# A change to a kernel

A Trainium2 kernel in raw Bass for eight cores. Each change is traced through the code before it is run; then its result is given, and at the end why.

## The inputs

From the reference program:

~~~python
D_MODEL = 1024
BATCH = 1
SEQ = 1024
DEPTH = 2
N_MIXERS = 2
N_FNET = (DEPTH + 1) // 2
N_RWKV = DEPTH // 2
FNET_GROUPS = 4
FNET_GROUP_DIM = D_MODEL // FNET_GROUPS
HEAD_DIM = 64
N_HEADS = D_MODEL // HEAD_DIM
N_DIR = 2
R_DECAY = max(32, int(round(1.8 * D_MODEL ** 0.5 / 32)) * 32)
R_AAA = max(32, int(round(1.8 * D_MODEL ** 0.5 / 32)) * 32)
R_GATE = max(32, int(round(0.6 * D_MODEL ** 0.8 / 32)) * 32)
D_FF = 256 * ((8 * D_MODEL // 3 + 255) // 256)
CONV_WIDTH = 3
RMS_EPS = 1e-6
GN_EPS = 64e-5
L2_EPS = 1e-12
kernel_name = 'hybrid_fnet_rwkv7_encoder'
_drawn_inputs = setup_inputs
def setup_inputs(seed: int = 0) -> dict:
    key = jax.random.key(seed)
    ks = iter(jax.random.split(key, 32))
    nrm = lambda shape, scale: jax.random.normal(next(ks), shape, jnp.float32) * scale
    uni = lambda shape, lo, hi: jax.random.uniform(next(ks), shape, jnp.float32, lo, hi)
    d = D_MODEL
    return {
        'x': nrm((BATCH, SEQ, d), 1.0),
        'norm_mix_g': 1.0 + nrm((DEPTH, d), 0.05),
        'norm_ffn_g': 1.0 + nrm((DEPTH, d), 0.05),
        'norm_final_g': 1.0 + nrm((d,), 0.05),
        'fnet_w_o': nrm((N_FNET, d, d), d ** -0.5),
        'fnet_b_o': nrm((N_FNET, d), 0.01),
        'rwkv_mu': uni((N_RWKV, 2, 6, d), 0.0, 0.5),
        'rwkv_w_rkv': nrm((N_RWKV, 3, d, d), d ** -0.5),
        'rwkv_w0': uni((N_RWKV, N_DIR, d), -6.0, -1.0),
        'rwkv_w1': nrm((N_RWKV, N_DIR, d, R_DECAY), d ** -0.5),
        'rwkv_w2': nrm((N_RWKV, N_DIR, R_DECAY, d), 0.1 * R_DECAY ** -0.5),
        'rwkv_a0': nrm((N_RWKV, N_DIR, d), 0.1),
        'rwkv_a1': nrm((N_RWKV, N_DIR, d, R_AAA), d ** -0.5),
        'rwkv_a2': nrm((N_RWKV, N_DIR, R_AAA, d), R_AAA ** -0.5),
        'rwkv_g1': nrm((N_RWKV, d, R_GATE), d ** -0.5),
        'rwkv_g2': nrm((N_RWKV, R_GATE, d), R_GATE ** -0.5),
        'rwkv_k_k': 0.85 + nrm((N_RWKV, d), 0.05),
        'rwkv_k_a': 1.0 + nrm((N_RWKV, d), 0.05),
        'rwkv_r_k': nrm((N_RWKV, N_HEADS, HEAD_DIM), 0.1),
        'rwkv_ln_w': 1.0 + nrm((N_RWKV, d), 0.05),
        'rwkv_ln_b': nrm((N_RWKV, d), 0.01),
        'rwkv_w_o': nrm((N_RWKV, d, d), d ** -0.5),
        'ffn_w_in': nrm((DEPTH, d, 2 * D_FF), d ** -0.5),
        'ffn_conv_w': nrm((DEPTH, CONV_WIDTH, 2 * D_FF), CONV_WIDTH ** -0.5),
        'ffn_conv_b': nrm((DEPTH, 2 * D_FF), 0.01),
        'ffn_w_out': nrm((DEPTH, D_FF, d), D_FF ** -0.5),
    }
def setup_inputs(seed=0):
    import zlib
    import numpy as np
    out = dict(_drawn_inputs(seed))
    spreads = {}
    factors = {'fnet_b_o': 4.031,
     'rwkv_w1': 8.0,
     'rwkv_w2': 8.0,
     'rwkv_a0': 3.952,
     'rwkv_ln_w': 2.882,
     'rwkv_ln_b': 21.933,
     'ffn_conv_b': 5.827}
    for name, (base, spread) in spreads.items():
        noise = np.random.default_rng([zlib.crc32(name.encode()), seed]).standard_normal(out[name].shape)
        drawn = base * np.exp(spread * noise) if base else spread * noise
        out[name] = jnp.asarray(drawn.astype(out[name].dtype))
    for name, factor in factors.items():
        out[name] = (out[name] * factor).astype(out[name].dtype)
    return out
~~~

## The kernel

This version passes the check below. Parts that the changes do not touch are left out, as marked.

~~~python
from contextlib import ExitStack
import numpy as np
import concourse.bass as bass
from concourse import mybir
F32 = mybir.dt.float32
F32R = mybir.dt.float32r
I32 = mybir.dt.int32
ALU = mybir.AluOpType
ACT = mybir.ActivationFunctionType
AX = mybir.AxisListType
P = 128
D = 1024
S = 1024
KT = D // P
HALF = 512
GROUPS = 4
# ... lines 17 to 22 left out
HD = 64
NZ = 2
CH = 64
NCH = S // CH
# ... lines 27 to 52 left out
    def sb(self, name, shape, dt=F32):
        return self.stack.enter_context(self.nc.sbuf_tensor(f"{self.stage}_{name}", shape, dt))
    def ps(self, name, shape, dt=F32):
# ... lines 56 to 58 left out
def after(eng, sem, count):
    if not (isinstance(count, int) and count <= 0):
        eng.wait_ge(sem, count)
# ... lines 62 to 68 left out
    for dst, src in ahead:
        sp.dma_start(dst, src).then_inc(done, 16)
    sp.wait_ge(done, 16 * len(ahead))
def identity(pool, idn, done, count):
    pool.memset(idn[:, :], 0.0).then_inc(done, 1)
    pool.wait_ge(done, count + 1)
    pool.affine_select(out=idn[:, :], in_=idn[:, :], compare_op=ALU.not_equal, fill=1.0, base=0, pattern=[[-1, P]],
                       channel_multiplier=1).then_inc(done, 1)
# ... lines 77 to 94 left out
def fnet(nc, sems, io, h, x_hi, x_lo, rstd, ahead):
# ... lines 96 to 107 left out
    te, to = ([h[:, 2 * u + i, :].rearrange("p (g d) -> p g d", g=GROUPS) for u in range(2)] for i in range(2))
# ... lines 109 to 116 left out
    with Buffers(nc, "fn", sems) as b:
# ... lines 118 to 140 left out
        ps = b.ps("ps", [P, 8, HALF])
# ... lines 142 to 156 left out
        with nc.Block() as block:
# ... lines 158 to 221 left out
            def _(act):
# ... lines 223 to 260 left out
                def spread(n):
                    u = n % 2
                    act.wait_ge(s["wf"], 2 * n + 2)
                    after(act, s["pe_n"], n - 1)
                    act.copy(w_hi[u], wf[u]).then_inc(s["w_hi"], 1)
# ... lines 266 to 418 left out
            def _(pe):
# ... lines 420 to 478 left out
                small = ps[:, 7, 0:2 * GROUPS].rearrange("p (g n) -> p g n", g=GROUPS)
# ... lines 480 to 483 left out
                small = ps[:, 7, 2 * GROUPS:2 * GROUPS + 2]
# ... lines 485 to 832 left out
def mix_project(nc, sems, old_sems, put_sems, io, scr, fetch, kall, h, rstd, w_hi, w_lo, w, gain, mu, pick, spare):
# ... lines 834 to 840 left out
    with Buffers(nc, "mp", sems) as b:
# ... lines 842 to 854 left out
        ps = b.ps("ps", [P, 8, HALF])
# ... lines 856 to 899 left out
        left, turns, stored = {}, {}, {}
# ... lines 901 to 1136 left out
OWN = CH * 2
BLOCKS = S // OWN
NPOS = NCH - OWN // CH
# ... lines 1140 to 1142 left out
def states(nc, sems, old_sems, put_sems, io, scr, fetch, keys, first, k_o, hn_o, wide_h, v_o, hid_o, r_o, g_o, early_tile, pc_o,
           edge):
    NB, LEN = CH // 16, NPOS * CH
    NTB = LEN // P
    BP = 2 * NB * NPOS
    HL, HH = slice(0, HD), slice(HD, P)
    half = (HL, HH)
    NPAIR = NPOS // 2
# ... lines 1151 to 1164 left out
    with Buffers(nc, "st", sems) as b:
# ... lines 1166 to 1169 left out
        kk, sq, inv, sg, ag, ep = (once[:, int(bounds[n]):int(bounds[n + 1])] for n in range(6))
# ... lines 1171 to 1195 left out
        LF, DI = ([early_tile[:, n * LEN:(n + 1) * LEN].rearrange("p (n t) -> p n t", t=CH), b.sb(f"{name}1", [P, NPOS, CH])]
# ... lines 1197 to 1202 left out
        M, Y2, Y0 = (mid_[:, n * LEN:(n + 1) * LEN].rearrange("p (n t) -> p n t", t=CH) for n in range(3))
        BT = b.sb("BT", [P, NPOS, HD])
        sub, tri, prod = (b.sb(n, [BP, 16, 16]) for n in ("sub", "tri", "prod"))
# ... lines 1206 to 1223 left out
        pm = b.ps("pm", [P, 2, 8, CH])
# ... lines 1225 to 1277 left out
        MEM_FIRST, MEM_DONE = 7, 33
# ... lines 1279 to 1316 left out
        with nc.Block() as block:
            @block.sync
            def _(sp):
# ... lines 1320 to 1326 left out
                def load_receptance(n):
# ... lines 1328 to 1331 left out
                    for tile_, dst, k, c in pieces(n):
                        src = io["w_rkv"][0, k.start * P:k.stop * P, tile_ * P + c.start:tile_ * P + c.stop]
                        sp.dma_start(dst, src.rearrange("(k p) n -> p k n", p=P)).then_inc(s_w0[tile_], 16)
                def send_blocks(t):
                    q = t % 2
                    sp.wait_ge(s["gd"], taken["L", t, 1][1])
                    for hh in range(2):
                        for k in range(NB):
                            p0 = HD * hh + 16 * k
# ... lines 1341 to 1346 left out
                def return_blocks(t):
# ... lines 1348 to 1353 left out
                    for hh in range(2):
                        for k in range(NB):
                            p0 = HD * hh + 16 * k
# ... lines 1357 to 1387 left out
            def _(pool):
                done = [0]
                def ordered(make):
                    after(pool, s["mem"], done[0])
                    make().then_inc(s["mem"], 1)
                    done[0] += 1
# ... lines 1394 to 1398 left out
                ordered(lambda: pool.affine_select(out=idn[:, :], in_=idn[:, :], compare_op=ALU.not_equal, fill=1.0, base=0,
                                                   pattern=[[-1, P]], channel_multiplier=1))
# ... lines 1401 to 1408 left out
                ordered(lambda: pool.affine_select(out=tri[:, :, :], in_=tri[:, :, :], compare_op=ALU.not_equal, fill=1.0,
                                                   base=0, pattern=[[-1, 16], [1, 16]], channel_multiplier=0))
                for hh in range(2):
                    eye = one[half[hh], hh, :]
                    ordered(lambda eye=eye: pool.affine_select(out=eye, in_=eye, compare_op=ALU.not_equal, fill=1.0, base=0,
                                                               pattern=[[-1, HD]], channel_multiplier=1))
                    up, lw = upper[half[hh], :], lower[half[hh], :]
                    of = off[half[hh], :].rearrange("p (a b) -> p a b", b=16)
                    ordered(lambda up=up: pool.affine_select(out=up, in_=up, compare_op=ALU.is_ge, fill=0.0, base=-1,
                                                             pattern=[[1, CH]], channel_multiplier=-1))
                    ordered(lambda lw=lw: pool.affine_select(out=lw, in_=lw, compare_op=ALU.is_ge, fill=0.0, base=-1,
                                                             pattern=[[-1, CH]], channel_multiplier=1))
                    ordered(lambda of=of: pool.affine_select(out=of, in_=of, compare_op=ALU.is_ge, fill=0.0, base=-1,
                                                             pattern=[[16, NB], [0, 16]], channel_multiplier=-1))
# ... lines 1423 to 1427 left out
                ordered(lambda: pool.affine_select(out=flip[:, :], in_=flip[:, :], compare_op=ALU.not_equal, fill=1.0, base=1 - P,
                                                   pattern=[[1, P]], channel_multiplier=1))
# ... lines 1430 to 1443 left out
                def values(t):
# ... lines 1445 to 1449 left out
                    src = scr["vrow"][0:LEN, t * P:(t + 1) * P].rearrange("(n s) (h i) -> s n h i", s=CH, h=2)
# ... lines 1451 to 1488 left out
            def _(act):
# ... lines 1490 to 1526 left out
                def own_hidden():
                    act.wait_ge(s["flip"], 1)
                    for g in range(2):
                        act.copy(v_back[:, g * HALF:(g + 1) * HALF],
                                 pm[:, g, :, :].rearrange("p c t -> p (c t)")).then_inc(s["vr"], 1)
# ... lines 1532 to 1562 left out
                def own_keys():
                    act.wait_ge(s_own_key, 16 * EDGE)
                    tail = kg[:, EDGE - 1, :].rearrange("p (k t) -> p k t", t=CH)
                    for dst, k0, k1 in ((k_o, 0, KT), (hid_o, KT, KT + 2)):
                        for c, src in edges(kg, 1, k0, k1):
                            act.copy(dst[:, :, c], src).then_inc(s["own"], 1)
                        act.copy(dst[:, :, WIN - 1:WIN], tail[:, k0:k1, CH - 1:CH]).then_inc(s["own"], 1)
                def body(i, early, mid, late, linked):
                    t = i + 2
                    def steps(*places):
                        for n in places if linked else ():
                            carry(i - 1, n)
                            if i == KT and n == 12:
                                act.wait_ge(s["gate"], 1)
                                for dst, src in taken_out(g_o, g_bank):
                                    act.copy(dst, src).then_inc(s["end"], 1)
                    if i == -1:
                        act.wait_ge(s["mem"], MEM_DONE)
# ... lines 1581 to 1607 left out
                    if early:
                        act.wait_ge(s["dve"], V_N * t + V_NORM)
                        after(act, s["dve"], V_N * (t - 1) + V_K)
                        act.copy(inv[:, :].rearrange("p (k h d) -> p k h d", h=2, d=HD),
                                 norm[:, :, :].unsqueeze(3).to_broadcast([P, NTB, 2, HD])).then_inc(s["act"], 1)
# ... lines 1613 to 1656 left out
            def _(dve):
# ... lines 1658 to 1669 left out
                dve.wait_ge(s["mem"], MEM_FIRST)
# ... lines 1671 to 1675 left out
                def take(kind, t, g):
                    at = place[kind, t, g]
                    dve.wait_ge(s["gram"], at + 1)
                    src = pg[:, at % 2, 0:NPAIR, :]
                    if kind == "L":
                        after(dve, s["merge"], M_N * (t - 2) + m_place["M", 1] + 1)
                        dve.tensor_tensor(pairs(LF[t % 2][:, :, :])[:, :, g, :], src,
                                          upper[:, :].unsqueeze(1).to_broadcast([P, NPAIR, CH]), ALU.mult).then_inc(s["gd"], 1)
                    else:
                        after(dve, s["merge"], M_N * t)
                        dve.tensor_tensor(slots(AR)[:, :, 1 + g, :], src,
                                          lower[:, :].unsqueeze(1).to_broadcast([P, NPAIR, CH]), ALU.mult).then_inc(s["gd"], 1)
                def substitute(t, rows):
                    if 1 in rows:
                        dve.wait_ge(s["rd"], 16 * t + 16)
                        after(dve, s["iw"], 16 * t)
                    for r in rows:
                        after(dve, s["sub"], 30 * t + 2 * (r - 1))
                        dve.tensor_tensor(prod[:, 0:r, 0:r], tri[:, 0:r, 0:r].rearrange("p s j -> p j s"),
                                          sub[:, 0:r, r:r + 1].rearrange("p s o -> p o s").to_broadcast([BP, r, r]),
                                          ALU.mult).then_inc(s["sub"], 1)
                        dve.wait_ge(s["sub"], 30 * t + 2 * r - 1)
                        dve.tensor_reduce(tri[:, r, 0:r], prod[:, 0:r, 0:r], AX.X, ALU.add).then_inc(s["sub"], 1)
                    if 15 in rows:
                        dve.wait_ge(s["sub"], 30 * t + 30)
                        dve.sem_inc(s["inv"], 1)
                def add(kind, dst, i, g):
                    at = m_place[kind, g]
                    dve.wait_ge(s["merge"], M_N * i + at + 1)
                    dve.tensor_tensor(dst[:, UNITS[g], :], pm[:, at % 2, 0:size(UNITS[g]), :], Y0[:, UNITS[g], :],
                                      ALU.add).then_inc(s["md"], 1)
                def operator(i, n):
                    g, odd = n // 2, n % 2
                    at = m_place["O", n]
                    dve.wait_ge(s["merge"], M_N * i + at + 1)
                    after(dve, s["link"], NPOS * (i - 1))
                    shape = [P, size(PAIRED[g]), 2, HD]
                    dve.tensor_tensor(ops[i % 2][:, odd::2, :, :][:, PAIRED[g]], pairs(pm[:, at % 2, 0:size(UNITS[g]), :]),
                                      one[:, :, :].unsqueeze(1).to_broadcast(shape), ALU.add).then_inc(s["md"], 1)
# ... lines 1715 to 1753 left out
                def own_inputs():
# ... lines 1755 to 1759 left out
                    for c, src in edges(hg, 2, 0, KT):
                        dve.tensor_copy(wide_h[:, :, c], src).then_inc(s["wide"], 1)
# ... lines 1762 to 1797 left out
                def own_bk(z):
# ... lines 1799 to 1801 left out
                    dve.wait_ge(s["merge"], M_N * (KT - 1))
# ... lines 1803 to 1820 left out
                def own_bonus():
# ... lines 1822 to 1826 left out
                    dve.wait_ge(s["we"], NZ)
# ... lines 1828 to 1845 left out
                def body(i, early, mid, late, linked):
# ... lines 1847 to 1850 left out
                    if i == -1:
                        dve.wait_ge(s["mem"], MEM_DONE)
# ... lines 1853 to 1896 left out
            def _(pe):
                pe.wait_ge(s["mem"], MEM_FIRST)
# ... lines 1899 to 1910 left out
                def within(kind, t, g):
# ... lines 1912 to 1925 left out
                    mm.then_inc(s["gram"], 1)
                def merge(t, *kinds):
                    lf, di, x = LF[t % 2], DI[t % 2], abk[t % 2]
                    factors = {"M": (lf, di), "Y0": (di, BT), "Y1": (M, Y0), "Y2": (M, Y1), "Y3": (M, Y2)}
                    needs = {"M": (), "Y0": (), "Y1": ("M", "Y0"), "Y2": ("Y1",), "Y3": ("Y2",), "O": ("Y3",)}
                    for at, (kind, g) in enumerate(merges):
                        if kind not in kinds:
                            continue
                        gg = g // 2 if kind == "O" else g
                        sem, value = m_taken[merges[at - 2]]
                        after(pe, s[sem], per_tile[sem] * (t if at >= 2 else t - 1) + value if at >= 2 or t else 0)
                        for need in needs[kind]:
                            sem, value = m_taken[need, gg]
                            pe.wait_ge(s[sem], per_tile[sem] * t + value)
                        if kind == "M":
                            pe.wait_ge(s["f"], t + 1)
                            pe.wait_ge(s["ir"], 128 * t + 128)
                        if kind == "Y0":
                            pe.wait_ge(s["ga"], taken["B", t, 1][1])
                        if kind == "O":
                            pe.wait_ge(s["gd"], taken["R", t, 1][1])
                        for n in range(size(UNITS[gg])):
                            j = UNITS[gg].start + n
                            if kind == "O":
                                h = half[g % 2]
                                for a in range(2):
                                    pe.matmul(pm[half[a], at % 2, n, :], AR[h, j, a, :], Y3[h, j, :], start=n == 0, stop=False)
                                continue
                            for h in half:
                                mm = pe.matmul(pm[h, at % 2, n, :], factors[kind][0][h, j, :], factors[kind][1][h, j, :],
                                               start=True, stop=True)
                        for j in range(UNITS[gg].start, UNITS[gg].stop) if kind == "O" else ():
                            hh, c = j % 2, j - j % 2 + g % 2
                            mm = pe.matmul(pm[half[1 - hh], at % 2, j - UNITS[gg].start, :], x[:, 2, c, :], one[:, hh, :], start=False,
                                           stop=j + 2 >= UNITS[gg].stop)
                        mm.then_inc(s["merge"], 1)
# ... lines 1962 to 1978 left out
                def own_hidden():
                    pe.wait_ge(s["v"], 3)
                    pe.wait_ge(s["mem"], MEM_DONE)
# ... lines 1982 to 2003 left out
                def own_norm():
                    pe.wait_ge(s["mem"], MEM_DONE)
# ... lines 2006 to 2048 left out
                def body(i, early, mid, late, linked):
                    t = i + 2
                    left = iter(range(NPOS))
# ... lines 2052 to 2143 left out
def own_output(nc, sems, io, y_o, before, last, edge, bonus, g_o, h_o, h2, n2, ahead):
    (ask, step_in, br, kv) = edge
    HL, HH = slice(0, HD), slice(HD, P)
    with Buffers(nc, "oo", sems) as b:
# ... lines 2148 to 2158 left out
        pm = b.ps("pm", [P, KT, 256])
# ... lines 2160 to 2177 left out
        with nc.Block() as block:
# ... lines 2179 to 2222 left out
            def _(act):
# ... lines 2224 to 2227 left out
                act.activation(sd[:, :, :], pm[:, :, 0:WIN], ACT.Sqrt, bias=eps[:, 0:1]).then_inc(s_a, 1)
# ... lines 2229 to 2267 left out
def own_feed_forward(nc, sems, io, out, out_stored, h2, n2, w, wo, c, gain):
    RW = FF_RING
    in_view = io["ffn_in"][1].rearrange("(k p) n -> p k n", p=P)
    with Buffers(nc, "of", sems) as b:
# ... lines 2272 to 2296 left out
        with nc.Block() as block:
# ... lines 2298 to 2311 left out
            def _(pool):
# ... lines 2313 to 2315 left out
                pool.affine_select(out=idn[:, :], in_=idn[:, :], compare_op=ALU.not_equal, fill=1.0, base=0,
                                   pattern=[[-1, P]], channel_multiplier=1).then_inc(s_mem, 1)
# ... lines 2318 to 2349 left out
            def _(act):
                def spread(i):
                    after(act, s_wo[i % RW], 16 * (i // RW))
                    after(act, s_dn, i - 1)
                    act.copy(wo_hi[i % 2][:, :, :], wo[i % RW][:, :, :]).then_inc(s_whi, 1)
# ... lines 2355 to 2411 left out
                    f = slice(hf * HALF, (hf + 1) * HALF)
                    dve.scalar_tensor_tensor(y[:, f], dn[:, hf, :], stat[:, 2:3], gain[:, f], ALU.mult, ALU.mult).then_inc(s_n, 1)
                dve.wait_ge(s_n, 3)
                dve.sem_inc(s_n, 1)
def recurrence(nc, sems, old_sems, scr, pc, first, St, spare, G, BK, ask, y_o, before):
    NP = NZ * KT
    NCH = OWN // CH
    NB = CH // 16
    G, BK = ([t[:, n] for n in range(OWN // CH)] for t in (G, BK))
    with Buffers(nc, "wkv", sems) as b:
        SV = [b.sb(f"SV{i}", [P, NP, 2, HD]) for i in range(2)]
# ... lines 2423 to 2437 stand in the diff
        off = b.sb("off", [P, CH])
        pg = b.ps("pg", [P, 2, 4, P])
        pm = b.ps("pm", [P, 2, 8, CH])
        pq = b.ps("pq", [P, 2, 8, CH])
# ... lines 2442 to 2456 stand in the diff
                def load(n, q):
                    after(sp, s["pe_x"], 2 * n - 2)
                    after(sp, s["pe_y"], 2 * n - 2)
                    after(sp, s["pe_s"], 2 * n - 2)
                    after(sp, s["tr"], 4 * n - 4)
                    for hh in range(2):
# ... lines 2463 to 2496 stand in the diff
                def ordered(make):
                    after(pool, s["mem"], done[0])
                    make().then_inc(s["mem"], 1)
                    done[0] += 1
                ordered(lambda: pool.memset(mask[:, :, :], 1.0))
                for hh in range(2):
                    for f in range(2):
                        mk = mask[HD * hh:HD * hh + HD, f, :]
                        ordered(lambda mk=mk, f=f: pool.affine_select(
                            out=mk, in_=mk, compare_op=ALU.is_ge, fill=0.0, base=f - 1, pattern=[[1, CH]],
                            channel_multiplier=-1))
# ... lines 2508 to 2524 stand in the diff
                        ordered(lambda hh=hh, q=q: pool.memset(LR[q][other[hh], :, 1 + hh, :], 0.0))
                pool.wait_ge(s["mem"], MEM_DONE)
                for n in range(NCH):
                    q = n % 2
                    pool.wait_ge(s[f"vt{q}"], 64 * (n // 2) + 64)
                    for hh in range(2):
                        after(pool, s["vc"], 2 * n + hh)
                        pool.tensor_copy(UV[q][other[hh], :, hh, :], SV[q][other[hh], :, hh, :]).then_inc(s["vc"], 1)
                pool.wait_ge(s["vc"], 2 * NCH)
                for n in range(NCH):
                    pool.wait_ge(s["tri"], 16 * n + 16)
                    after(pool, s["f"], n)
                    after(pool, s["pe_m"], 2 * n)
                    pool.tensor_tensor(F[:, :, :], LR[n % 2][:, :, 0, :], off[:, :].unsqueeze(1).to_broadcast([P, NP, CH]),
# ... lines 2539 to 2541 left out
            def _(pe):
                def gram(n, q):
                    for u in range(4):
                        bank = pairs_of_banks[u % 2]
                        after(pe, s["tri"], 16 * n + 4 * u - 4)
                        for k in range(4):
                            for hh in range(2):
                                mm = pe.matmul(bank[hh][:, k * P:(k + 1) * P], BK[q][half[hh], 4 * u + k, :, :],
                                               G[q][half[hh], 4 * u + k, hh, :, :], start=True, stop=True)
                                if k == 3:
                                    mm.then_inc(s["gram"], 1)
                def turn(n, q):
                    for u, bank in enumerate((py, pm)):
                        after(pe, s["bt"], 4 * n + 2 * u - 2)
                        for k in range(8):
                            for hh in range(2):
                                mm = pe.transpose(bank[:, hh, k, :],
                                                  BK[q][half[hh], 8 * u + k, :, :].rearrange("p f t -> p (f t)"),
                                                  idn[half[hh], half[hh]])
                                if k == 7:
                                    mm.then_inc(s["tr"], 1)
                def small(out, lhs, rhs):
                    for k in range(8):
                        for hh in range(2):
# ... lines 2566 to 2576 stand in the diff
                    after(pe, s["sv"], 4 * n)
                    pe.wait_ge(s["in"], 3)
                    for g in range(2):
                        after(pe, s["sum"], 2 * n + g - 1)
                        for k in range(8):
                            for hh in range(2):
                                j = 8 * g + k
# ... lines 2584 to 2598 stand in the diff
                            for hh in range(2):
                                j = 8 * g + k
                                mm = pe.matmul(pq[half[hh], g, k, :], BT[q][:, j, hh, :], UV[q][:, j, hh, :],
                                               start=True, stop=True)
                        mm.then_inc(s["pe_s"], 1)
                    for g in range(2):
                        after(pe, s["y"], 2 * n + g - 1)
                        pe.wait_ge(s["bt"], 4 * NCH)
                        for k in range(8):
                            j = 8 * g + k
                            for hh in range(2):
                                pe.matmul(py[half[hh], g, k, :], SV[q][:, j, hh, :], G[q][:, j, hh, 1, :], start=True,
                                          stop=False)
                            for hh in range(2):
                                mm = pe.matmul(py[half[hh], g, k, :], UV[q][:, j, hh, :], LR[q][:, j, 1 + hh, :],
                                               start=False, stop=True)
                        mm.then_inc(s["pe_y"], 1)
                for n in range(NCH):
                    gram(n, n % 2)
                    pe.wait_ge(s["mem"], MEM_IDN)
                    turn(n, n % 2)
                pe.wait_ge(s["tri"], 16 * NCH)
                for j in range(NP):
                    for h in half:
                        mm = pe.matmul(pg[h, 0, 0, j:j + 1], first[h, j, :], ask[h, j // KT, j % KT:j % KT + 1], start=True,
# ... lines 2624 to 2631 stand in the diff
                def turned(n, q):
                    for g in range(4):
                        hh, j0 = g % 2, 8 * (g // 2)
                        act.wait_ge(s["tr"], 4 * n + g + 1)
                        after(act, s["pe_s"], 2 * n - 2)
                        act.copy(BT[q][:, j0:j0 + 8, hh, :], (py, pm)[g // 2][:, hh, :, :]).then_inc(s["bt"], 1)
                def merged(n):
# ... lines 2639 to 2646 stand in the diff
                        act.wait_ge(s["pe_x"], 2 * n + g + 1)
                        act.copy(X[:, gs, :], pq[:, g, :, :]).then_inc(s["x"], 1)
# ... lines 2649 to 2656 stand in the diff
                        after(act, s["pe_y"], 2 * n)
                        for hh in range(2):
                            act.copy(SV[1 - q][half[hh], gs, hh, :], St[half[hh], gs, :]).then_inc(s["sv"], 1)
                    for g in range(2):
                        gs = slice(8 * g, 8 * g + 8)
                        act.wait_ge(s["pe_y"], 2 * n + g + 1)
                        act.copy(y_o[:, n, gs, :], py[:, g, :, :]).then_inc(s["y"], 1)
                for hh in range(2):
# ... lines 2665 to 2674 stand in the diff
                def triangles(n, q, some):
                    for g in some:
                        hh, j0 = g % 2, 4 * (g // 2)
                        dve.wait_ge(s["gram"], 8 * n + g + 1)
                        bank = pairs_of_banks[g // 2 % 2][hh]
                        for part, dst in ((other[hh], G[q][other[hh], j0:j0 + 4, hh, :, :]),
                                          (half[hh], LR[q][half[hh], j0:j0 + 4, 0:2 + hh:1 + hh, :])):
                            mk = mask[part, :, :].unsqueeze(1).to_broadcast([HD, 4, 2, CH])
# ... lines 2683 to 2706 stand in the diff
                        after(dve, s["st"], 2 * n + g - 1)
                        dve.tensor_tensor(sum_[:, gs, :], pq[:, g, :, :], St[:, gs, :], ALU.add).then_inc(s["sum"], 1)
                        dve.wait_ge(s["sum"], 2 * n + g + 1)
                        after(dve, s["sv"], 4 * n)
                        decay = pc[:, bass.ds(n, 1), gs].rearrange("p c j -> p (c j)").unsqueeze(2).to_broadcast([P, 8, HD])
                        dve.tensor_tensor(St[:, gs, :], sum_[:, gs, :], decay, ALU.mult).then_inc(s["st"], 1)
# ... lines 2713 to 2727 stand in the diff
    "fnet_gain": (P, D), "fnet_fold": (D, D), "fnet_nyq": (P, D), "fnet_b": (P, KT),
    "mix_gain": (P, KT), "ffn_gain": (2, P, KT), "final_gain": (P, D),
    "mu": (6, P, KT, 2), "w_rkv": (3, D, D), "w1": (D, NZ * RANK), "w2": (NZ * RANK, D),
    "a1": (D, NZ * RANK), "a2": (NZ * RANK, D), "g1": (D, RG), "g2": (RG, D), "vec": (P, 7, KT), "bias": (P, D),
    "ln": (P, 2, KT), "w_o": (D, D), "ffn_in": (2, D, 2 * DFF), "ffn_out": (2, DFF, D), "ffn_conv": (2, P, 2 * FT, 4),
    "turned": (P, S), "dirs": (P, NPOS * CH), "rows": (P, NPOS * CH), "go_on": (P, NPOS), "pick": (P, BLOCKS),
    "place": (P, 2 * S // P), "gather": (P, G_VALUE + 1), "inside": (P, WIN),
}
WHOLE = ("turned", "place", "gather")
def program(nc, io, out):
    scr = {n: nc.dram_tensor(f"scr_{n}", list(shape), F32, kind="Internal").ap() for n, shape in {
# ... lines 2739 to 2746 stand in the diff
    with ExitStack() as shared:
        out_stored = shared.enter_context(nc.semaphore("out_stored"))
        everywhere = shared.enter_context(nc.sbuf_tensor("everywhere", [P, KT * S + S], F32))
        fetch = shared.enter_context(nc.sbuf_tensor("fetch", [P, G_VALUE + 1], I32))
        h = everywhere[:, 0:KT * S].rearrange("p (k t) -> p k t", k=KT)
        rstd = everywhere[:, KT * S:]
        kall = everywhere[:, 0:NPOS * LINE].rearrange("p (n k t) -> p n k t", k=KT + 2, t=CH)
        first_sems, mix_sems, put_sems, states_sems, later_sems = (Semaphores(nc) for _ in range(5))
        def act_pair(b, name, shape):
            return b.sb(name + "_hi", shape, F32R), b.sb(name + "_lo", shape, F32R)
        with Buffers(nc, "l0", first_sems) as top:
# ... lines 2758 to 2769 left out
            feed_forward(nc, first_sems, "f0", h, rstd, ff_gain, x_hi, x_lo, ff_w, io["ffn_in"][0], io["ffn_out"][0], taps,
                         scr["h"].rearrange("(c p) (k t) -> c p k t", p=P, t=CH), ahead, io["w_rkv"][1],
                         [mix_w[:, 0, :], mix_w[:, 1, :]] + [t[:, :, :].rearrange("p k n -> p (k n)") for t in ff_w])
            mix_project(nc, mix_sems, first_sems, put_sems, io, scr, fetch, kall, h, rstd, x_hi, x_lo, mix_w, mix_gain, mu, pick, ff_w)
        first_sems.free()
        with Buffers(nc, "l1", later_sems) as top:
            first = top.sb("first", [P, NZ * KT, HD])
            k_o = top.sb("k_o", [P, KT, WIN])
            widths = [KT * (WIN + 2), KT * WIN, KT * (WIN + 2), KT * WIN, KT * WIN, 2 * WIN]
            spare = top.sb("own", [P, sum(widths)])
# ... lines 2780 to 2784 left out
            pc = top.sb("pc", [P, OWN // CH, NZ * KT])
            edge = [top.sb(n, [P, NZ, KT] + more) for n, more in (("ask", []), ("step", [2]), ("br", []), ("kv", []))]
            early_tile = top.sb("early", [P, 5 * NPOS * CH])
            states(nc, states_sems, mix_sems, put_sems, io, scr, fetch, everywhere, first, k_o, hn_o, wide_h, v_o, hid_o, r_o, g_o,
# ... lines 2789 to 2791 left out
            bonus, last = k_o, top.sb("last", [P, NZ * KT, HD])
# ... lines 2793 to 2795 left out
            recurrence(nc, later_sems, states_sems, scr, pc, first, last, spare[:, widths[0] + widths[1]:], G, BK, edge[0], y_o, before)
# ... lines 2797 to 2847 left out
    for z, on in enumerate((ahead, ~ahead)):
# ... lines 2849 to 2876 left out
def layout(x, norm_mix_g, norm_ffn_g, norm_final_g, fnet_w_o, fnet_b_o, rwkv_mu, rwkv_w_rkv, rwkv_w0, rwkv_w1,
# ... lines 2878 to 2882 left out
    half, last = by_group[:, 0:P], np.zeros((P, D), np.float32)
# ... lines 2884 to 2909 left out
def kernel(**inputs):
# ... lines 2911 to 2921 left out
    for name, shape in INPUTS.items():
        assert maps[0][name].shape == shape, (name, maps[0][name].shape, shape)
        io[name] = nc.dram_tensor(name, list(shape), I32 if name in WHOLE else F32, kind="ExternalInput").ap()
# ... lines 2925 to 2928 left out
~~~

## The check

Each version is built for the chip and then run in the instruction-level simulator with its race detector on. The run must end, and the outputs must be finite and agree with the reference within bounds. A version can fail by a data race, a semaphore race, a deadlock, NaN or inf, wrong values, a read of memory that it has not written, or a refusal by the build. The simulator fills memory that was never written with NaN and refuses most reads of bytes that still belong to an earlier tile.

## Change 1, to the kernel above

~~~diff
--- before.py
+++ after.py
@@ -2423,15 +2423,15 @@
         UV = [b.sb(f"UV{i}", [P, NP, 2, HD]) for i in range(2)]
         LR = [b.sb(f"LR{i}", [P, NP, 3, CH]) for i in range(2)]
         BT = [b.sb(f"BT{i}", [P, NP, 2, HD]) for i in range(2)]
-        sub = b.sb("sub", [P, 16, 16])
-        inv = b.sb("inv", [P, 16, 16])
+        sub = [b.sb(f"sub{i}", [P, 16, 16]) for i in range(2)]
+        inv = b.sb("inv", [P, 2, 16, 16])
         prod = b.sb("prod", [P, 16, 16])
-        DI = b.sb("DI", [P, NP, CH])
+        DI, DIt = ([b.sb(f"{n}{i}", [P, NP, CH]) for i in range(2)] for n in ("DI", "DIt"))
         F = b.sb("F", [P, NP, CH])
-        M = b.sb("M", [P, NP, CH])
-        DIt = b.sb("DIt", [P, NP, CH])
-        invt = b.sb("invt", [P, 16, 16])
-        U1, U2, U3 = (b.sb(f"U{i}", [P, NP, HD]) for i in range(3))
+        M = (b.sb("M", [P, NP, CH]), DI[0])
+        invt = sub
+        U1, U2 = (b.sb(f"U{i}", [P, NP, HD]) for i in range(2))
+        U3 = U1
         X, sum_ = (spare[:, i * NP * HD:(i + 1) * NP * HD].rearrange("p (j t) -> p j t", t=HD) for i in range(2))
         idn = b.sb("idn", [P, P])
         mask = b.sb("mask", [P, 2, CH])
@@ -2442,15 +2442,21 @@
         py = b.ps("py", [P, 2, 8, CH])
         pairs_of_banks = ([pg[:, n, :, :].rearrange("p k c -> p (k c)") for n in range(2)],
                           [pq[:, n, :, :].rearrange("p k c -> p (k c)") for n in range(2)])
-        names = ("mem", "in", "vt0", "vt1", "gram", "tri", "tr", "bt", "wr", "rd", "sub", "inv", "iw", "ir", "f", "pe_m", "m",
-                 "pe_x", "x", "pe_u1", "u1", "pe_u2", "u2", "pe_u3", "u3", "pe_u", "u", "vc", "pe_s", "sum", "st", "sv", "pe_y",
+        names = ("mem", "in", "vt0", "vt1", "gram", "tri", "tr", "bt", "wr0", "wr1", "rd0", "rd1", "sub", "inv", "iw0",
+                 "iw1", "ir0", "ir1", "irt0", "irt1", "f", "pe_m", "m", "uv", "pe_x", "x", "pe_u1", "u1", "pe_u2", "u2", "pe_u3", "u3", "pe_u", "u", "vc", "pe_s", "sum", "st", "sv", "pe_y",
                  "y", "ask", "before")
         s = {n: b.sem(f"s_{n}") for n in names}
-        MEM_MASK, MEM_IDN, MEM_DONE = 5, 7, 18
+        MEM_MASK, MEM_IDN, MEM_INV, MEM_DONE = 5, 7, 10, 21
         HL = slice(0, HD)
         HH = slice(HD, P)
         half = (HL, HH)
         other = (HH, HL)
+        def send_half(eng, n, hh):
+            eng.wait_ge(s["tri"], 16 * n + 16)
+            for k in range(NB):
+                p0 = HD * hh + 16 * k
+                eng.dma_start(scr["blocks"][n, hh, k].rearrange("j s t -> s j t"),
+                              LR[n][p0:p0 + 16, :, 0, 16 * k:16 * k + 16]).then_inc(s[f"wr{n}"], 16)
         with nc.Block() as block:
             @block.sync
             def _(sp):
@@ -2463,34 +2469,34 @@
                         for z, rows in enumerate((scr["vrow"][NPOS * CH:S, :], scr["own_vt"])):
                             vsrc = rows[n * CH:(n + 1) * CH, :].rearrange("s (t h i) -> s t h i", t=KT, h=2)
                             sp.dma_start(SV[q][other[hh], z * KT:(z + 1) * KT, hh, :], vsrc[:, :, hh, :]).then_inc(s[f"vt{q}"], 16)
-                def exchange(n, q):
+                def take_in(n):
+                    sp.wait_ge(s[f"wr{n}"], 128)
+                    sp.dma_start(sub[n][:, :, :].rearrange("p s t -> p (s t)"),
+                                 scr["blocks"][n].rearrange("h k j s t -> (h k j) (s t)")).then_inc(s[f"rd{n}"], 16)
+                def put_back(n):
+                    sp.wait_ge(s["inv"], n + 1)
+                    for name, t in (("inverse", inv[:, n, :, :]), ("inverse_t", invt[n][:, :, :])):
+                        sp.dma_start(scr[name][n].rearrange("h k j s t -> (h k j) (s t)"),
+                                     t.rearrange("p s t -> p (s t)")).then_inc(s[f"iw{n}"], 16)
+                def spread(n, dst, name, landed):
+                    sp.wait_ge(s[f"iw{n}"], 32)
                     for hh in range(2):
-                        sp.wait_ge(s["tri"], 16 * n + 16)
                         for k in range(NB):
                             p0 = HD * hh + 16 * k
-                            sp.dma_start(scr["blocks"][hh, k].rearrange("j s t -> s j t"),
-                                         LR[q][p0:p0 + 16, :, 0, 16 * k:16 * k + 16]).then_inc(s["wr"], 16)
-                    sp.wait_ge(s["wr"], 128 * n + 128)
-                    after(sp, s["inv"], n)
-                    sp.dma_start(sub[:, :, :].rearrange("p s t -> p (s t)"),
-                                 scr["blocks"].rearrange("h k j s t -> (h k j) (s t)")).then_inc(s["rd"], 16)
-                    sp.wait_ge(s["inv"], n + 1)
-                    sp.dma_start(scr["inverse"].rearrange("h k j s t -> (h k j) (s t)"),
-                                 inv[:, :, :].rearrange("p s t -> p (s t)")).then_inc(s["iw"], 16)
-                    sp.dma_start(scr["inverse_t"].rearrange("h k j s t -> (h k j) (s t)"),
-                                 invt[:, :, :].rearrange("p s t -> p (s t)")).then_inc(s["iw"], 16)
-                    sp.wait_ge(s["iw"], 32 * n + 32)
-                    after(sp, s["pe_u"], 2 * n)
-                    for dst, src in ((DI, "inverse"), (DIt, "inverse_t")):
-                        for hh in range(2):
-                            for k in range(NB):
-                                p0 = HD * hh + 16 * k
-                                sp.dma_start(dst[p0:p0 + 16, :, 16 * k:16 * k + 16],
-                                             scr[src][hh, k].rearrange("j s t -> s j t")).then_inc(s["ir"], 16)
+                            sp.dma_start(dst[n][p0:p0 + 16, :, 16 * k:16 * k + 16],
+                                         scr[name][n, hh, k].rearrange("j s t -> s j t")).then_inc(s[f"{landed}{n}"], 16)
                 for n in range(NCH):
                     load(n, n % 2)
                 for n in range(NCH):
-                    exchange(n, n % 2)
+                    send_half(sp, n, 0)
+                    take_in(n)
+                sp.wait_ge(s["mem"], MEM_DONE)
+                put_back(0)
+                spread(0, DI, "inverse", "ir")
+                put_back(1)
+                spread(0, DIt, "inverse_t", "irt")
+                spread(1, DI, "inverse", "ir")
+                spread(1, DIt, "inverse_t", "irt")
             @block.gpsimd
             def _(pool):
                 done = [0]
@@ -2508,17 +2514,18 @@
                 ordered(lambda: pool.memset(idn[:, :], 0.0))
                 ordered(lambda: pool.affine_select(out=idn[:, :], in_=idn[:, :], compare_op=ALU.not_equal, fill=1.0,
                                                    base=0, pattern=[[-1, P]], channel_multiplier=1))
-                ordered(lambda: pool.memset(inv[:, :, :], 0.0))
-                ordered(lambda: pool.affine_select(out=inv[:, :, :], in_=inv[:, :, :], compare_op=ALU.not_equal,
-                                                   fill=1.0, base=0, pattern=[[-1, 16], [1, 16]],
-                                                   channel_multiplier=0))
+                ordered(lambda: pool.memset(inv[:, :, :, :], 0.0))
+                for n in range(2):
+                    ordered(lambda n=n: pool.affine_select(out=inv[:, n, :, :], in_=inv[:, n, :, :], compare_op=ALU.not_equal,
+                                                           fill=1.0, base=0, pattern=[[-1, 16], [1, 16]],
+                                                           channel_multiplier=0))
                 ordered(lambda: pool.memset(off[:, :], 1.0))
                 for hh in range(2):
                     mk = off[HD * hh:HD * hh + HD, :].rearrange("p (a b) -> p a b", b=16)
                     ordered(lambda mk=mk: pool.affine_select(
                         out=mk, in_=mk, compare_op=ALU.is_ge, fill=0.0, base=-1, pattern=[[16, NB], [0, 16]],
                         channel_multiplier=-1))
-                for t in (DI, DIt):
+                for t in (*DI, *DIt):
                     ordered(lambda t=t: pool.memset(t[:, :, :], 0.0))
                 for hh in range(2):
                     for q in range(2):
@@ -2566,11 +2573,12 @@
                             mm = pe.matmul(out(half[hh], k), lhs(half[hh], k), rhs(half[hh], k), start=True, stop=True)
                     return mm
                 def merge(n):
-                    pe.wait_ge(s["ir"], 256 * n + 256)
+                    pe.wait_ge(s[f"ir{n}"], 128)
                     pe.wait_ge(s["f"], n + 1)
                     pe.wait_ge(s["bt"], 4 * NCH)
+                    after(pe, s["u3"], 2 * n)
                     for g in range(2):
-                        small(lambda h, k: pm[h, g, k, :], lambda h, k: DI[h, 8 * g + k, :],
+                        small(lambda h, k: pm[h, g, k, :], lambda h, k: DI[n][h, 8 * g + k, :],
                               lambda h, k: F[h, 8 * g + k, :]).then_inc(s["pe_m"], 1)
                 def advance(n, q, landed):
                     pe.wait_ge(s[f"vt{q}"], landed)
@@ -2584,15 +2592,20 @@
                                 mm = pe.matmul(pq[half[hh], g, k, :], G[q][:, j, hh, 0, :], SV[q][:, j, hh, :],
                                                start=True, stop=True)
                         mm.then_inc(s["pe_x"], 1)
-                    for out, ps, left, right, need in (("pe_u1", pm, M, X, "x"), ("pe_u2", pq, M, U1, "u1"),
-                                                       ("pe_u3", pm, M, U2, "u2"), ("pe_u", pq, DIt, U3, "u3")):
+                    for out, ps, left, right, need in (("pe_u1", pm, M[n], X, "x"), ("pe_u2", pq, M[n], U1, "u1"),
+                                                       ("pe_u3", pm, M[n], U2, "u2"), ("pe_u", pq, DIt[n], U3, "u3")):
+                        if out == "pe_u":
+                            pe.wait_ge(s[f"irt{n}"], 128)
                         for g in range(2):
                             pe.wait_ge(s["m"], 2 * n + 2)
                             pe.wait_ge(s[need], 2 * n + g + 1)
                             small(lambda h, k: ps[h, g, k, :], lambda h, k: left[h, 8 * g + k, :],
                                   lambda h, k: right[h, 8 * g + k, :]).then_inc(s[out], 1)
+                    if n + 1 < NCH:
+                        merge(n + 1)
                     for g in range(2):
-                        pe.wait_ge(s["u"], 4 * n + 2 * g + 2)
+                        pe.wait_ge(s["u"], 2 * n + g + 1)
+                        pe.wait_ge(s["uv"], 2 * n + g + 1)
                         pe.wait_ge(s["vc"], 2 * n + 2)
                         pe.wait_ge(s["bt"], 4 * NCH)
                         for k in range(8):
@@ -2624,8 +2637,8 @@
                                        stop=True)
                 mm.then_inc(s["ask"], 1)
                 pe.wait_ge(s["mem"], MEM_DONE)
+                merge(0)
                 for n in range(NCH):
-                    merge(n)
                     advance(n, n % 2, 64 * (n // 2 + 1))
             @block.scalar
             def _(act):
@@ -2639,8 +2652,7 @@
                     for g in range(2):
                         gs = slice(8 * g, 8 * g + 8)
                         act.wait_ge(s["pe_m"], 2 * n + g + 1)
-                        after(act, s["pe_u"], 2 * n)
-                        act.copy(M[:, gs, :], pm[:, g, :, :]).then_inc(s["m"], 1)
+                        act.copy(M[n][:, gs, :], pm[:, g, :, :]).then_inc(s["m"], 1)
                 def advanced(n, q):
                     for g in range(2):
                         gs = slice(8 * g, 8 * g + 8)
@@ -2649,8 +2661,9 @@
                     for g in range(2):
                         gs = slice(8 * g, 8 * g + 8)
                         act.wait_ge(s["pe_u"], 2 * n + g + 1)
-                        for hh in range(2):
-                            act.copy(UV[q][half[hh], gs, hh, :], pq[half[hh], g, :, :]).then_inc(s["u"], 1)
+                        act.copy(UV[q][HL, gs, 0, :], pq[HL, g, :, :]).then_inc(s["u"], 1)
+                    if n + 1 < NCH:
+                        merged(n + 1)
                     for g in range(2):
                         gs = slice(8 * g, 8 * g + 8)
                         act.wait_ge(s["st"], 2 * n + g + 1)
@@ -2665,10 +2678,11 @@
                     act.copy(SV[0][half[hh], :, hh, :], first[half[hh], :, :]).then_inc(s["in"], 1)
                 for n in range(NCH):
                     turned(n, n % 2)
+                    send_half(act, n, 1)
                 act.wait_ge(s["ask"], 1)
                 act.copy(before[:, :, :].rearrange("p z k -> p (z k)"), pg[:, 0, 0, 0:NP]).then_inc(s["before"], 1)
+                merged(0)
                 for n in range(NCH):
-                    merged(n)
                     advanced(n, n % 2)
             @block.vector
             def _(dve):
@@ -2683,24 +2697,27 @@
                             dve.tensor_tensor(dst, bank[part, :].rearrange("p (j f t) -> p j f t", f=2, t=CH), mk,
                                               ALU.mult).then_inc(s["tri"], 1)
                 def substitute(n):
-                    dve.wait_ge(s["rd"], 16 * n + 16)
-                    after(dve, s["iw"], 32 * n)
+                    dve.wait_ge(s[f"rd{n}"], 16)
                     for t in range(1, 16):
                         after(dve, s["sub"], 30 * n + 2 * (t - 1))
-                        dve.tensor_tensor(prod[:, 0:t, 0:t], inv[:, 0:t, 0:t].rearrange("p s j -> p j s"),
-                                          sub[:, 0:t, t:t + 1].rearrange("p s o -> p o s").to_broadcast([P, t, t]),
+                        dve.tensor_tensor(prod[:, 0:t, 0:t], inv[:, n, 0:t, 0:t].rearrange("p s j -> p j s"),
+                                          sub[n][:, 0:t, t:t + 1].rearrange("p s o -> p o s").to_broadcast([P, t, t]),
                                           ALU.mult).then_inc(s["sub"], 1)
                         dve.wait_ge(s["sub"], 30 * n + 2 * t - 1)
-                        dve.tensor_reduce(inv[:, t, 0:t], prod[:, 0:t, 0:t], AX.X, ALU.add).then_inc(s["sub"], 1)
+                        dve.tensor_reduce(inv[:, n, t, 0:t], prod[:, 0:t, 0:t], AX.X, ALU.add).then_inc(s["sub"], 1)
                     dve.wait_ge(s["sub"], 30 * n + 30)
-                    dve.tensor_copy(invt[:, :, :], inv[:, :, :].rearrange("p t j -> p j t")).then_inc(s["inv"], 1)
+                    dve.tensor_copy(invt[n][:, :, :], inv[:, n, :, :].rearrange("p t j -> p j t")).then_inc(s["inv"], 1)
                 def solved(n):
                     for ready, ps, done, dst in (("pe_u1", pm, "u1", U1), ("pe_u2", pq, "u2", U2), ("pe_u3", pm, "u3", U3)):
                         for g in range(2):
                             gs = slice(8 * g, 8 * g + 8)
                             dve.wait_ge(s[ready], 2 * n + g + 1)
                             dve.tensor_tensor(dst[:, gs, :], ps[:, g, :, :], X[:, gs, :], ALU.add).then_inc(s[done], 1)
-                def advanced(n):
+                def advanced(n, q):
+                    for g in range(2):
+                        gs = slice(8 * g, 8 * g + 8)
+                        dve.wait_ge(s["pe_u"], 2 * n + g + 1)
+                        dve.tensor_copy(UV[q][HH, gs, 1, :], pq[HH, g, :, :]).then_inc(s["uv"], 1)
                     for g in range(2):
                         gs = slice(8 * g, 8 * g + 8)
                         dve.wait_ge(s["pe_s"], 2 * n + g + 1)
@@ -2713,15 +2730,14 @@
                 dve.tensor_copy(St[:, :, :], first[:, :, :]).then_inc(s["in"], 1)
                 dve.wait_ge(s["mem"], MEM_MASK)
                 triangles(0, 0, range(8))
-                triangles(1, 1, range(4))
-                dve.wait_ge(s["mem"], MEM_DONE)
+                triangles(1, 1, range(8))
+                dve.wait_ge(s["mem"], MEM_INV)
                 substitute(0)
-                triangles(1, 1, range(4, 8))
                 substitute(1)
                 dve.wait_ge(s["in"], 3)
                 for n in range(NCH):
                     solved(n)
-                    advanced(n)
+                    advanced(n, n % 2)
 INPUTS = {
     "x_tok": (S, D), "x_mirror": (FOLD, D), "x_feat": (D, S), "alt": (1, FOLD + 2),
     "cos_tok": (FOLD, FOLD + 2), "sin_tok": (FOLD, FOLD), "grp": (P, 6 * P), "nyq": (HD, 5 * P),
@@ -2739,8 +2755,8 @@
         "h": (NCH * P, KT * CH), "own_rstd": (P, WIN + 2), "key": (NCH * P, LINE), "vt": (2 * S, HALF),
         "snaps": ((SNAPS + 1) * P, KT * CH), "parts": (2, CH // 16, NPOS, 16, 16), "solved": (2, CH // 16, NPOS, 16, 16),
         "own_vt": (OWN, D),
-        "blocks": (2, CH // 16, NZ * KT, 16, 16), "inverse": (2, CH // 16, NZ * KT, 16, 16),
-        "inverse_t": (2, CH // 16, NZ * KT, 16, 16)}.items()}
+        "blocks": (2, 2, CH // 16, NZ * KT, 16, 16), "inverse": (2, 2, CH // 16, NZ * KT, 16, 16),
+        "inverse_t": (2, 2, CH // 16, NZ * KT, 16, 16)}.items()}
     scr["vrow"] = scr["vt"].rearrange("(s b) n -> s (b n)", b=2)
     scr["keys"] = scr["key"].rearrange("(c p) (k t) -> c p k t", p=P, t=CH)
     scr["snap"] = scr["snaps"].rearrange("(b p) (k t) -> b p k t", p=P, t=CH)
~~~

### Trace

1. Hunks in order.
- Buffers: `sub`, `DI`, `DIt` become pairs; `inv` gains an axis n; `M = (M, DI[0])`; `invt = sub`; `U3 = U1`.
- Semaphores: `wr`, `rd`, `iw`, `ir` become per n; `irt0/1` and `uv` are new. MEM_INV=10, MEM_DONE=21. `send_half` is new.
- sync: `exchange` is split into `take_in`, `put_back`, `spread`; the waits `after(sp, s["pe_u"], 2 * n)` and `after(sp, s["inv"], n)` go.
- gpsimd: two selects on `inv`; four memsets for `DI`/`DIt`.
- PE: `merge(1)` moves inside `advance(0)`; new waits on `irt`, `uv`, `u3`.
- ACT: sends half 1, copies only the low half of UV, drops the `pe_u` wait before M, and `merged(1)` moves.
- DVE: all triangles come first, waits for MEM_INV, copies the high half of UV.
- DRAM: `blocks`, `inverse`, `inverse_t` gain a leading 2.

2. Memory-setup counts. Mask: memset and four selects, 5. Identity: 7. `inv`: memset 8, selects 9 and 10, matching MEM_INV. `off`: 11, then 12 and 13. Four zeroed tiles: 17. Four `LR` memsets: 21, matching MEM_DONE. Each `ordered` waits for the previous count, so each threshold has one meaning.

3. DVE now starts `substitute` at 10 instead of MEM_DONE. Does it touch anything set up later? It reads `inv[:, n]`, `sub[n]` and `prod`; none belongs to setup steps 11 to 21. The `LR` memsets cover `other[hh]` at slot `1 + hh`: HH slot 1, HL slot 2. DVE triangles write HL slots 0,1 and HH slots 0,2. These are disjoint.

4. Startup progress. `gram(0)` at u=3 needs tri 8; `gram(1)` needs 12, 16, 20, 24. DVE supplies these because, after its one wait for MEM_MASK, its triangles wait only on gram. `turn(1)` needs ACT's copies for n=0, which wait only on `tr`. ACT then waits tri 16 in `send_half`, reached without ACT. ACT's `turned(1)` follows. sync's `take_in(0)` waits for all eight sends. DVE's `substitute(0)` waits rd0 after both triangle sets, whose PE work needs no substitution. No cycle appears. Last trip: tri reaches 32, both engines send n=1, wr1 reaches 128 and rd1 reaches 16.

5. Two queues increment `wr0`. Each sends 4 DMAs of 16, total 128, and the wait is for 128. The Trainium skill's page on DMA says only the full count means that all data landed. The threshold is the full total of everything that ever increments this semaphore, so a partial mix cannot pass it. `iw{n}` is 2×16=32; `ir{n}` and `irt{n}` are 8×16=128; all are full totals.

6. `send_half` shapes. Source `LR[n][p0:p0+16, :, 0, 16k:16k+16]` is 16×16×16, destination `blocks[n,hh,k]` as s j t is the same. `take_in` flattens h,k,j to 2·4·16=128 rows of 256 elements, as `sub[n]` holds. The DRAM index n separates the trips, so nothing of n=1 overwrites bytes of n=0.

7. `invt[n]` is `sub[n]`. Does the transposed copy overwrite a live operand? For t=15 the product reads `sub[n]`, the reduce follows, then `wait_ge(s["sub"], 30*n+30)` precedes the copy. `rd{n}` had landed. `put_back(n)` waits `inv >= n+1`. No later write touches `sub[n]`, and `take_in(1)` goes to `sub[1]`. For n=1, the first `prod` write waits sub 30, so the last reduce of n=0 has read it.

8. `inv` contents. Both copies begin as identity; rows are filled below the diagonal, and `inv[:, 1]` does not depend on `inv[:, 0]`. The removed `iw` wait protected one shared tile from its outgoing DMA; with two tiles, no DMA reads what `substitute(1)` writes.

9. `DI`/`DIt` zeroing. sync waits MEM_DONE before the first spread, so zeros precede blocks. PE's `merge(n)` waits ir{n}; `pe_u` waits irt{n}. The old `pe_u` wait before refilling is unnecessary since each tile is filled once.

10. `M[1]` is `DI[0]`. ACT writes it in `merged(1)` after `pe_m` ≥ 3, then ≥ 4. Readers of `DI[0]` as the inverse: `merge(0)`, which raised `pe_m` to 2 earlier. Its DMA writes were awaited by PE through ir0. In `advance(0)` the products use `M[0]`, a separate tile, and `DIt[0]`. `merge(1)` reads `DI[1]`. Both gs slices are wholly overwritten, and the n=1 products wait m ≥ 4.

11. `F` is single. Pool's n=1 write waits pe_m 2, when `merge(0)` is complete. PE's `merge(1)` waits f 2. Pool needs nothing from `advance(0)`, so no circular wait follows.

12. `pm` trips. After `turn`, `bt` 8 guards it. `merge(0)` writes; ACT reads to m=2; `pe_u1` waits m 2. DVE reads to u1=2, and `pe_u2` waits that before `pe_u3` writes `pm`. DVE reads to u3=2; `merge(1)` waits u3 ≥ 2. ACT reads to m=4; the n=1 `pe_u1` waits m 4. Every overwrite is covered.

13. `U3 = U1`. DVE writes U3 after `pe_u3` ≥ g+1, having already waited `pe_u2` ≥ 2 in the previous group, so PE finished both reads of U1. At n=1, U1 is rewritten after DVE's `advanced(0)` waited `pe_u` ≥ 2, which ends reads of U3. `X` is still needed by u3; ACT rewrites it only after its `st` waits in `advanced(0)`, and those DVE operations follow u3.

14. UV split. Pool writes HH slot 0 and HL slot 1; ACT writes HL slot 0; DVE writes HH slot 1. PE waits `u`, `uv` ≥ 2n+g+1 and `vc` ≥ 2n+2 before `pe_s`. One ACT copy per g gives u=1,2 then 3,4, which agrees with the changed threshold. The same waits guard `pe_s` overwriting `pq[g]`.

15. Could ACT and DVE collide in `pq` bank g? Both are released by the same `pe_u` value and may overlap. ACT reads partitions 0–63, DVE 64–127: quadrants 0,1 against 2,3. The Trainium skill's PSUM page measures pairs in different quadrants of one bank as clean. PE meanwhile writes only the other bank. A detector coarser than a quadrant would object; the printed lines do not show one.

16. Steady progress. In `advance(0)` PE finishes `pe_u`, then `merge(1)` waits ir1, f 2, u3 2. sync's `put_back(1)` needs inv 2, produced before DVE enters `solved(0)`. ACT copies UV, then `merged(1)`, then `st`. PE's `pe_s` needs u and uv, already released; DVE's sum, `st` and ACT's `sv` then follow. At n=1 `pe_x` waits sv 4 and sum 1, 2; `sv` gains four at n=0. The last trip has no further merge.

17. Space. +4 KiB `DI`, +4 `DIt`, +1 `sub`, +1 `inv`, −1 `invt`, −4 for U: net +5 KiB per partition. Some of the lines that allocate other buffers are left out, so the total cannot be formed. Seven more semaphores likewise cannot be totalled against the 256 on the core, of which some are reserved.

18. Weighing: no fault found. The riskiest new accesses are ACT's write of `DI[0]` as `M[1]`, closed by `act.wait_ge(s["pe_m"], 2 * n + g + 1)`, and the shared `pq` bank, separated by quadrant. What stays open is the unseen space total. The forecast is a pass.

Verdict before the run: it passes the check (chance of passing: 80 in 100).

### Result

The version passed the check. It also gave the right result on a Trainium2 chip.

## Why change 1 passed

A near version failed with a semaphore race:

~~~text
SemaphoreRace: PE (I-15237) waits for semaphore $115 wkv_s_irt >= 128, which can be met by SP (I-14706) (incremented it to 16), SP (I-14707) (incremented it to 32), SP (I-14708) (incremented it to 48), SP (I-14709) (incremented it to 64), SP (I-14710) (incremented it to 80), SP (I-14711) (incremented it to 96), SP (I-14712) (incremented it to 112), SP (I-14713) (incremented it to 128) and also by SP (I-14724) (incremented it to 144), SP (I-14725) (incremented it to 160), SP (I-14726) (incremented it to 176), SP (I-14727) (incremented it to 192), SP (I-14728) (incremented it to 208), SP (I-14729) (incremented it to 224), SP (I-14730) (incremented it to 240), SP (I-14731) (incremented it to 25 [cut]
~~~

From that version to this one (the hunks that bear on the fault; 2 others are left out):

~~~diff
--- before.py
+++ after.py
@@ -2443,6 +2443,6 @@
         pairs_of_banks = ([pg[:, n, :, :].rearrange("p k c -> p (k c)") for n in range(2)],
                           [pq[:, n, :, :].rearrange("p k c -> p (k c)") for n in range(2)])
-        names = ("mem", "in", "vt0", "vt1", "gram", "tri", "tr", "bt", "wr0", "wr1", "rd", "sub", "inv", "iw", "ir", "irt", "f", "pe_m", "m",
-                 "uv", "pe_x", "x", "pe_u1", "u1", "pe_u2", "u2", "pe_u3", "u3", "pe_u", "u", "vc", "pe_s", "sum", "st", "sv", "pe_y",
+        names = ("mem", "in", "vt0", "vt1", "gram", "tri", "tr", "bt", "wr0", "wr1", "rd0", "rd1", "sub", "inv", "iw0",
+                 "iw1", "ir0", "ir1", "irt0", "irt1", "f", "pe_m", "m", "uv", "pe_x", "x", "pe_u1", "u1", "pe_u2", "u2", "pe_u3", "u3", "pe_u", "u", "vc", "pe_s", "sum", "st", "sv", "pe_y",
                  "y", "ask", "before")
         s = {n: b.sem(f"s_{n}") for n in names}
@@ -2473,17 +2473,17 @@
                     sp.wait_ge(s[f"wr{n}"], 128)
                     sp.dma_start(sub[n][:, :, :].rearrange("p s t -> p (s t)"),
-                                 scr["blocks"][n].rearrange("h k j s t -> (h k j) (s t)")).then_inc(s["rd"], 16)
+                                 scr["blocks"][n].rearrange("h k j s t -> (h k j) (s t)")).then_inc(s[f"rd{n}"], 16)
                 def put_back(n):
                     sp.wait_ge(s["inv"], n + 1)
                     for name, t in (("inverse", inv[:, n, :, :]), ("inverse_t", invt[n][:, :, :])):
                         sp.dma_start(scr[name][n].rearrange("h k j s t -> (h k j) (s t)"),
-                                     t.rearrange("p s t -> p (s t)")).then_inc(s["iw"], 16)
+                                     t.rearrange("p s t -> p (s t)")).then_inc(s[f"iw{n}"], 16)
                 def spread(n, dst, name, landed):
-                    sp.wait_ge(s["iw"], 32 * n + 32)
+                    sp.wait_ge(s[f"iw{n}"], 32)
                     for hh in range(2):
                         for k in range(NB):
                             p0 = HD * hh + 16 * k
                             sp.dma_start(dst[n][p0:p0 + 16, :, 16 * k:16 * k + 16],
-                                         scr[name][n, hh, k].rearrange("j s t -> s j t")).then_inc(s[landed], 16)
+                                         scr[name][n, hh, k].rearrange("j s t -> s j t")).then_inc(s[f"{landed}{n}"], 16)
                 for n in range(NCH):
                     load(n, n % 2)
@@ -2596,5 +2596,5 @@
                                                        ("pe_u3", pm, M[n], U2, "u2"), ("pe_u", pq, DIt[n], U3, "u3")):
                         if out == "pe_u":
-                            pe.wait_ge(s["irt"], 128 * n + 128)
+                            pe.wait_ge(s[f"irt{n}"], 128)
                         for g in range(2):
                             pe.wait_ge(s["m"], 2 * n + 2)
~~~

The easiest break is the arrival of `DIt[0]`. sync issues `spread(0, DIt, "inverse_t", "irt")` and later `spread(1, DIt, "inverse_t", "irt")`, and between them it never waits for the first spread to land. Its only waits there are on the `iw` count, which counts the DMAs that carry `inv` and `invt` out to `inverse` and `inverse_t` in DRAM.

In the near version both spreads raised one `irt`, and PE waited for `128 * n + 128`. The message shows this: PE I-15237 waits for `wkv_s_irt` >= 128, which SP I-14706 to I-14713 can meet, and so can increments starting at I-14724. The first eight are spread 0 of `DIt`; the later ones are spread 1.

The rule comes from the message, and the Trainium skill's DMA page gives the same reason. Completion is not FIFO per issuing engine, and two DMAs in flight on one semaphore can fill each other's count. A count of 128 could then release `pe_u` at n=0 with part of `DIt[0]` missing. The near version on a chip: not run.

Here `.then_inc(s[f"{landed}{n}"], 16)` gives each spread its own semaphore. Eight DMAs of 16 make 128, all that `irt{n}` ever receives, so `pe.wait_ge(s[f"irt{n}"], 128)` has one meaning. In the kernel before the change, sync waited `after(sp, s["pe_u"], 2 * n)` before refilling, so trip 1 could not count early.

The trace in hindsight. The forecast was right. Step 5 decided it: the threshold is "the full total of everything that ever increments this semaphore", with `iw{n}` at 2×16=32 and `ir{n}`, `irt{n}` at 8×16=128. One sentence of step 8 is false as worded: `put_back(1)` does read by DMA what `substitute(1)` writes, but only after `sp.wait_ge(s["inv"], n + 1)`; what holds is that no DMA of trip 0 reads `inv[:, 1]`. The step's conclusion stands. Step 18 ranked the reuse of `DI[0]` and the shared `pq` bank as riskiest and left out the landing counts, although step 5 had closed them. The result settles two doubts. Step 15's ACT and DVE reads of different quadrants of one `pq` bank raise nothing in the simulator, and the chip run gave the right result. Step 17's space and semaphore totals, which rested on left-out lines, fit.

To carry over. When a change lets DMAs of two trips be in flight together, check that each waited count is the full total of its semaphore, or that the issuer is held until the earlier trip's DMAs have landed or its count has been taken; issue order on the queue does not supply this.
